# A change to a kernel

A Trainium2 kernel in raw Bass. Each change is traced through the code before it is run; then its result is given, and at the end why.

## The inputs

From the reference program:

~~~python
D_MODEL = 2048
BATCH = 1
SEQ = 256
DEPTH = 2
PLE_DIM = 256
EPS = 1e-6
QBLK = 128
NEG_INF = -1e30
BIG = 1e6
NSA_HEADS = 8
NSA_KV = 2
NSA_GROUP = NSA_HEADS // NSA_KV
NSA_HD = 128
CMP_STRIDE = 16
CMP_LEN = 2 * CMP_STRIDE
SEL_LEN = 64
SEL_TOPK = 16
WIN = 512
N_BRANCH = 3
DIFF_HEADS = 8
DIFF_QK = 64
DIFF_V = 2 * DIFF_QK
A_Q = NSA_HEADS * NSA_HD
A_KV = NSA_KV * NSA_HD
A_GATE = NSA_HEADS * N_BRANCH
B_QK = DIFF_HEADS * 2 * DIFF_QK
B_V = DIFF_HEADS * DIFF_V
ATTN_IN = A_Q + 6 * A_KV + A_GATE + 2 * B_QK + B_V
MIX_OUT = A_Q + B_V
LRU_W = D_MODEL
LRU_BLOCKS = 8
LRU_BW = LRU_W // LRU_BLOCKS
CONV_W = 4
LRU_C = 8.0
D_FF = -(-8 * D_MODEL // (3 * 256)) * 256
N_ATTN = (DEPTH + 1) // 2
N_REC = DEPTH // 2
kernel_name = "hybrid_nsa_diff_rglru_trunk"
~~~

The reference program's inputs, by name, type and shape:

~~~text
x: float32 [1, 256, 2048]
p: float32 [2, 1, 256, 256]
g_mix: float32 [2, 2048]
g_ffn: float32 [2, 2048]
g_ple: float32 [2, 2048]
g_final: float32 [2048]
w_in_attn: float32 [1, 2048, 5656]
cmp_pe_k: float32 [1, 32, 128]
cmp_w1_k: float32 [1, 32, 128, 128]
cmp_w2_k: float32 [1, 128, 128]
cmp_pe_v: float32 [1, 32, 128]
cmp_w1_v: float32 [1, 32, 128, 128]
cmp_w2_v: float32 [1, 128, 128]
diff_lq1: float32 [1, 64]
diff_lk1: float32 [1, 64]
diff_lq2: float32 [1, 64]
diff_lk2: float32 [1, 64]
diff_subln: float32 [1, 8, 128]
w_out_attn: float32 [1, 2048, 2048]
w_in_rec: float32 [1, 2048, 4096]
conv_w: float32 [1, 4, 2048]
conv_b: float32 [1, 2048]
lru_wa: float32 [1, 8, 256, 256]
lru_ba: float32 [1, 2048]
lru_wx: float32 [1, 8, 256, 256]
lru_bx: float32 [1, 2048]
lru_lambda: float32 [1, 2048]
w_out_rec: float32 [1, 2048, 2048]
w_ffn_gate: float32 [2, 2048, 5632]
w_ffn_up: float32 [2, 2048, 5632]
w_ffn_down: float32 [2, 5632, 2048]
w_ple_proj: float32 [2, 256, 2048]
w_ple_gate: float32 [2, 2048, 2048]
~~~

## The kernel

This version passes the check below. Parts that the changes do not touch are left out, as marked.

~~~python
from contextlib import ExitStack
import math
import numpy as np
import concourse.bass as bass
from concourse import mybir
F32 = mybir.dt.float32
F32R = mybir.dt.float32r
BF16 = mybir.dt.bfloat16
ALU = mybir.AluOpType
ACT = mybir.ActivationFunctionType
AX_X = mybir.AxisListType.X
P = 128
NT = 2
S = NT * P
D = 2048
KD = D // P
DFF = 5632
KF = DFF // P
CW = 512
# ... lines 20 to 22 left out
HEADS = 8
KVG = 4
HD = 128
NCMP = 15
CSTR = 16
DQK = 64
# ... lines 29 to 42 left out
X_PARTS = (0, 256, 512, 1024, 1536, 2048)
# ... lines 44 to 49 left out
    def __init__(self, name, evac, banks=0, split=False, moved=0):
        self.name, self.evac, self.banks, self.split = name, evac, banks, split
        self.moved = moved
class Phase:
    def __init__(self, name, pairs, slots, kinds, src, cols, weight, first_turn=None, loop=False,
                 gain=None, dst=None, norm=None, stat=None):
        self.name, self.pairs, self.slots, self.kinds = name, pairs, slots, kinds
        self.src, self.cols, self.weight, self.loop = src, cols, weight, loop
# ... lines 58 to 61 left out
def build_phases():
    resid = Kind("resid", "v", 2, True, moved=4)
    ph = []
    def attn(name, kinds, cols, first=False, slots=(8, 8)):
        ph.append(Phase(name, 1, slots, kinds, "B", cols, ("w_in_attn", "w_in_attn"),
                        first_turn=first, norm=0))
    qk = Kind("qk", "a", 2)
    vb = Kind("vb", "v")
# ... lines 70 to 100 left out
        p.slot0, p.v0, p.turn0, p.hi0 = slot, dict(va), turn, hi
# ... lines 102 to 112 left out
        b.before = a
# ... lines 114 to 118 left out
def evac_no(p, i, r):
    e = p.kinds[r].evac
    before = sum(k.evac == e for k in p.kinds[:r])
    return e, i * p.per_v[e] + (p.v0[e] + before + 1)
# ... lines 123 to 164 left out
AT_UNIT = [t for t in range(49, 76) if (t + 2) % 8 != 7] + [*range(81, 89)]
# ... lines 166 to 173 left out
def by_pool(phases):
    named = {q.name: q for q in phases}
    stretches = ((named["qk0"].slot0, named["out0"].slot0 + 4),)
    starts = [named[n].slot0 + j for n in ("ffn0", "ple0", "xb", "ffn1", "ple1") for j in (1, 3, 5)]
    return sorted([t for a, b in stretches for t in range(a, b) if t % 2] + starts)
def unit_at(t, lag):
    return AT_UNIT.index(t - lag) if t - lag in AT_UNIT else None
def trunk(nc, x, p, g_mix, g_ffn, g_ple, g_final, w_in_attn, cmp_pe_k, cmp_w1_k, cmp_w2_k,
# ... lines 182 to 186 left out
    pool_slots = by_pool(phases)
    ctx = ExitStack()
    with ctx:
# ... lines 190 to 193 left out
        def at(name, shape, dt, offset):
            return nc.alloc_sbuf_tensor_at(name, [P, *shape], dt, offset=offset)
# ... lines 196 to 206 left out
        sg = put("sg", [NT, CW])
# ... lines 208 to 226 left out
        ssqb = put("ssqb", [NT, HEADS])
        rstdb = put("rstdb", [NT, HEADS])
# ... lines 229 to 231 left out
        s_off = big + 2 * KD * S * 4
# ... lines 233 to 236 left out
        vrow = at("vrow", [3, P], F32, s_off + 28672)
        gmix = at("gmix", [P], F32, s_off + 28672 + 3 * P * 4)
        p_tok = at("p_tok", [2, NT, PLE], F32, s_off)
        qaT = at("qaT", [HEADS, S], F32, a_off)
        qbT = at("qbT", [HEADS, S], F32, a_off + 8192)
# ... lines 242 to 248 stand in the diff
        o_t = [at("o_t0", [4, S], F32, s_off + 20480), at("o_t1", [4, S], F32, s_off + 8192)]
        cmpT = at("cmpT", [4, S], F32, s_off + 24576)
        o_all = at("o_all", [NT, D], F32, s_off + 28672)
        w2 = at("w2", [2, HD], F32, s_off + 45056)
        lam_in = at("lam_in", [4, DQK], F32, s_off + 46080)
        cz = [at("cz_k", [2, 2, NCMP * CSTR], F32, s_off + 47104),
              at("cz_v", [2, 2, NCMP * CSTR], F32, s_off)]
        pc_T = at("pc_T", [2, 4, P], F32, s_off + 50944)
        vc = at("vc", [2, HD], F32, s_off + 55040)
        sc_s = at("sc_s", [16, 16], F32, s_off + 56064)
        gz = at("gz", [2, 2 * NCMP + 2], F32, s_off + 57088)
        z_q = at("z_q", [2, P], F32, pT_off)
        sel = at("sel", [32], F32, pT_off + 1024)
        prob = at("prob", [2, CW], F32, pT_off)
# ... lines 263 to 267 left out
        xbT = at("xbT", [KD, XPAD], F32, s_off)
        xc = at("xc", [KD, S], F32, s_off + KD * XPAD * 4)
        yT = at("yT", [KD, S], F32, s_off + KD * XPAD * 4 + KD * S * 4)
        i_t = at("i_t", [2, 2, S], F32, s_off + KD * XPAD * 4 + 2 * KD * S * 4)
        gf = at("gf", [D], F32, s_off)
        fin = at("fin", [NT, D], F32, s_off + 8192)
        ps = ctx.enter_context(nc.psum_tensor("ps", [P, 8, CW], F32))
        TP, EX = 4, 6
        def sem(name):
            return ctx.enter_context(nc.semaphore(name))
# ... lines 278 to 282 left out
        lo_pool = sem("lo_pool")
        evac = {"v": sem("evac_v"), "a": sem("evac_a")}
        turned, turn_hi, turn_used = sem("turned"), sem("turn_hi"), sem("turn_used")
# ... lines 286 to 291 left out
        p_turned, p_hi, p_ready = sem("p_turned"), sem("p_hi"), sem("p_ready")
        gcol_ready = sem("gcol_ready")
        ssq_ready, ms_ready, rms_ready, rstd_ready = (sem("ssq_ready"), sem("ms_ready"),
                                                      sem("rms_ready"), sem("rstd_ready"))
        dve_step = sem("dve_step")
        o_turned, o_hi, o_lo = sem("o_turned"), sem("o_hi"), sem("o_lo")
# ... lines 298 to 304 stand in the diff
        cz_ready, z_done, gelu_done, w2_done, kv_cmp = (sem("cz_ready"), sem("z_done"), sem("gelu_done"),
                                                        sem("w2_done"), sem("kv_cmp"))
        c_scored, c_shift, c_exp, c_prob = sem("c_scored"), sem("c_shift"), sem("c_exp"), sem("c_prob")
        c_T, c_Tr, c_pv, c_out = sem("c_T"), sem("c_Tr"), sem("c_pv"), sem("c_out")
        lam_dots, lam_exps = sem("lam_dots"), sem("lam_exps")
# ... lines 310 to 320 left out
        W = {"w_in_attn": w_in_attn[0], "w_out_attn": w_out_attn[0], "w_in_rec": w_in_rec[0],
# ... lines 322 to 328 left out
        W = {k: v.rearrange("(k p) n -> p k n", p=P) for k, v in W.items()}
# ... lines 330 to 353 left out
        sgT = sg[:].rearrange("p m c -> p (m c)").rearrange("p (k t) -> p k t", k=4)
        def low_of(q, t):
            if isinstance(t, int) and t in pool_slots:
                return lo_pool, pool_slots.index(t) + 1
            first = t if isinstance(t, int) else q.slot0 + q.per_slot
            return lo_ready, t + 1 - sum(n < first for n in pool_slots)
        def is_late(p, i, r):
            return not p.loop and is_moved(p, i, r) and 2 * i + r == 3
        def tiles_of(t, c):
            return t[:, slice(4 * c, 4 * c + 4) if isinstance(c, int) else bass.ds(4 * c, 4), :]
        def column(q, i, r):
            return i if q.loop else 2 * i + r
        def finished_at(q, i, r, j, prev):
            c = None
            if j == 0 and prev and prev[0].slots[prev[2]] <= 9:
                c = two_before(q, i, r)
# ... lines 370 to 380 stand in the diff
            def load_slot(q, i, r, j):
                t = slot_no(q, i, r, j)
                s = ring_place(t, j)
                k0, nk, c0, w = slot_shape(q, r, j)
                if not (isinstance(t, int) and t < NRING):
                    sp.wait_ge(*low_of(q, t - NRING))
                col = q.cols[r] + c0 + i * (CW if q.loop else 2 * CW)
                weight = q.weight[r].replace("gate", "proj") if is_proj(q, j) else q.weight[r]
                src = W[weight][:, k0:k0 + nk, bass.ds(col, w)]
                dst = raw[:, s, 0:nk * w].rearrange("p (k n) -> p k n", k=nk)
                sp.dma_start(dst, src).then_inc(raw_in[s], 16)
# ... lines 392 to 405 left out
            def load_x(n):
                cols = slice(X_PARTS[n], X_PARTS[n + 1])
                sp.dma_start(h[:, :, cols], x[0].rearrange("(m p) d -> p m d", p=P)[:, :, cols]
                             ).then_inc(x_in[n], 16)
            def load_gates(q, b):
                if b == 0:
                    sp.wait_ge(w_used, q.slot0)
                for n, w in enumerate((lru_wa, lru_wx)):
                    sp.dma_start(lru_w[:, n, b], w[0, b].rearrange("(k p) e -> p k e", p=P)).then_inc(lru_in[b], 16)
            def load_positions(kind, j):
                if kind and j == 0:
                    sp.wait_ge(vec_turned, 2)
                l = slice(4 * j, 4 * j + 4)
                sp.dma_start(w1[kind][:, l], (cmp_w1_k, cmp_w1_v)[kind][0][l].rearrange("l d e -> d l e")
                             ).then_inc(w1_in[kind], 16)
            def run_chunk(q, i, r, prev):
                for j in range(q.slots[r]):
                    if q.name == "qa" and r == 0 and j in X_AT:
                        load_x(X_AT[j])
                    load_slot(q, i, r, j)
                    if q.name == "qa" and r == 0 and j in VEC_AT:
# ... lines 427 to 431 left out
                if q.name == "qa" and r == 1:
                    sp.dma_start(w2[:, 0, :], cmp_w2_k[0]).then_inc(w2_in, 16)
                    sp.dma_start(w2[:, 1, :], cmp_w2_v[0]).then_inc(w2_in, 16)
                    for n, v in enumerate((diff_lq1, diff_lk1, diff_lq2, diff_lk2)):
                        sp.dma_start(lam_in[:, n, :], v[0].partition_broadcast(P)).then_inc(lam_in_sem, 16)
                if q.name == "out0" and i == 0 and r == 1:
                    sp.wait_ge(scored, 32)
# ... lines 439 to 441 left out
                if q.name == "ple1" and i == 0 and r == 1:
                    sp.wait_ge(w_used, q.slot0)
                    sp.dma_start(gf[:], g_final.partition_broadcast(P)).then_inc(gf_in, 16)
            def after(prev):
                parts, done = 0, {"v": 0, "a": 0}
                for m in range(NT):
                    for e, c0, c1 in FINAL[m]:
                        parts, done[e] = parts + 1, done[e] + 1
                        if e == "a":
                            continue
                        sp.wait_ge(fin_ready[e], done[e])
                        sp.dma_start(out[0].rearrange("(m p) d -> p m d", p=P)[:, m, c0:c1], fin[:, m, c0:c1]
# ... lines 454 to 457 left out
        def _(pool):
# ... lines 459 to 480 left out
            nc.gpsimd.memset(z_q[:], 0.0).then_inc(z_clear, 1)
            step(nc.gpsimd.memset(sel[:], 0.0))
            for q in range(NQ - 1):
                step(nc.gpsimd.affine_select(out=sel[:], in_=sel[:], compare_op=ALU.not_equal, fill=1.0,
                                             base=-32 * q, pattern=[[-1, 32]], channel_multiplier=1))
# ... lines 486 to 500 stand in the diff
                                        ALU.subtract).then_inc(lo_pool, 1)
        @block.scalar
        def _(act):
            def split_slot(q, i, r, j):
                t = slot_no(q, i, r, j)
# ... lines 506 to 511 left out
                if q.slots[r] == 4:
                    hi, _, src = gate_halves(s)
                    nc.scalar.activation(hi, src, ACT.Copy).then_inc(hi_ready, 1)
                    return
                nc.scalar.activation(w_hi[:, s, 0:n], raw[:, s, 0:n], ACT.Copy).then_inc(hi_ready, 1)
            def evacuate(q, i, r):
                kind = q.kinds[r].name
                if q.kinds[r].evac != "a" and kind != "ple":
# ... lines 520 to 523 left out
                for m in range(NT):
                    acc = ps[:, 2 * r + m, :]
                    rs = rstd[:, q.norm, m:m + 1]
                    if kind == "gate":
# ... lines 528 to 531 left out
                        ins = nc.scalar.activation(sg[:, m], acc, ACT.Silu, scale=rs)
                    elif kind == "ple":
                        if m == 0 and 2 * i + r > 0:
                            act.wait_ge(evac["v"], evac_no(q, i, r)[1] - 1)
                        if m == 0:
                            act.wait_ge(tiles_ready, moves_before(q, i, r))
                        ins = nc.scalar.activation(sg[:, m], acc, ACT.Sigmoid, scale=rs)
                    else:
                        if m == 0:
                            act.wait_ge(turned, turn_no(q, i, r))
                        ins = nc.scalar.activation(stage[:, m], acc, ACT.Copy if kind == "qk" else
                                                   ACT.Gelu_apprx_tanh, scale=rs)
                ins.then_inc(sg_ready if kind == "ple" else evac["a"], 1)
            def turn_split(dst, k0, t0, gain, bank=4, banks=(0, 1)):
                for b in banks:
                    act.wait_ge(turned, t0 + (b + 1))
                    for f in range(2):
                        o = dst[0][:, k0 + 2 * b + f, :] if isinstance(k0, int) else \
                            dst[0][:, bass.ds(k0 + (2 * b + f), 1), :]
                        src = ps[:, bank + b, f * S:(f + 1) * S]
                        if gain is None:
                            ins = nc.scalar.activation(o, src, ACT.Copy)
                        else:
                            ins = nc.scalar.activation(o, src, ACT.Copy, scale=gain(k0 + 2 * b + f))
# ... lines 556 to 579 left out
            def aftermath(q, i, r):
# ... lines 581 to 585 left out
                if q.stat is not None:
                    done = evac["v"], evac_no(q, i, r)[1]
# ... lines 588 to 627 left out
            def after(prev):
                q, i, r = prev
                for m in range(NT):
                    acc, rs = ps[:, 2 * r + m, :], rstd[:, q.norm, m:m + 1]
# ... lines 632 to 634 left out
                    else:
                        act.wait_ge(last_gate, 1)
                        act.wait_ge(evac["v"], evac_no(q, i, r)[1] - 1)
                    nc.scalar.activation(sg[:, m], acc, ACT.Sigmoid, scale=rs).then_inc(sg_ready, 1)
                    nc.scalar.activation(tiny[:, 13 + m:14 + m], ident[:, 0:1], ACT.Sqrt)
                    if m:
                        act.wait_ge(evac["v"], evac_no(q, i, r)[1])
# ... lines 642 to 649 left out
                done = 0
                for m in range(NT):
                    for e, c0, c1 in FINAL[m]:
                        if e == "a":
# ... lines 654 to 658 left out
                            act.wait_ge(fin_ready["a"], done)
                            act.dma_start(out[0].rearrange("(m p) d -> p m d", p=P)[:, m, c0:c1], fin[:, m, c0:c1]
                                          ).then_inc(stored, 16)
            def attention(t):
# ... lines 663 to 668 left out
                if t == AT_GATES:
                    act.wait_ge(turn_used, turn_no(named["gkvc"], 0, 1))
                    nc.scalar.activation(gates_sb[:], gates_sb[:], ACT.Sigmoid).then_inc(gates_ready, 1)
                if t in AT_ZCOPY:
# ... lines 673 to 675 left out
                    for q in range(NQ):
                        rows = slice(32 * q, 32 * q + 2 * NCMP)
                        ins = nc.scalar.activation(z_q[rows, kind], ps[rows, EX + kind, 0:HD], ACT.Copy)
                    ins.then_inc(z_copied, 1)
                if t - 1 in AT_ZSUM:
                    kind = AT_ZSUM.index(t - 1)
                    act.wait_ge(z_done, kind + 1)
# ... lines 683 to 696 left out
                if (u := unit_at(t, 2)) is not None:
# ... lines 698 to 702 left out
                    else:
                        hd, m = divmod(u - 16, NT)
                        o = probTd[:, hd, (0, P)[m]:(P, 3 * P)[m]]
                        n = P * (m + 1)
                    nc.scalar.activation(o, ps[:, TP + u % 2, 0:n], ACT.Copy).then_inc(pT_ready, 1)
# ... lines 708 to 714 left out
                for grp, heads in heads_at(t - 1):
                    for hd in heads:
                        act.wait_ge(o_done, 16 + hd + 1)
                        for m in range(NT):
# ... lines 719 to 721 left out
                            nc.scalar.activation(junk[:, 0:P], o_all[:, m, (HEADS + hd) * P:(HEADS + hd + 1) * P],
                                                 ACT.Square, accum_out=ssqb[:, m, hd:hd + 1]).then_inc(b_sq, 1)
# ... lines 724 to 728 left out
                for c in AT_OUT.get(t, ()):
                    if c < 2:
                        act.wait_ge(o_turned, c + 1)
                        act.wait_ge(w_used, named["vb"].slot0 + 8 + 2 * c + 2)
# ... lines 733 to 736 left out
            def griffin(t):
# ... lines 738 to 762 left out
                if t in AT_SPLIT:
                    g = AT_SPLIT[t]
                    act.wait_ge(r_h, g + 1)
                    act.wait_ge(w_used, named["out1"].slot0 - 8 + 2 * g + 2)
# ... lines 767 to 780 left out
        def _(dve):
# ... lines 782 to 787 left out
            def split_slot(q, i, r, j):
# ... lines 789 to 795 left out
                if q.slots[r] == 4:
                    hi, lo, src = gate_halves(s)
                    nc.vector.tensor_tensor(lo, src, hi.bitcast(F32), ALU.subtract).then_inc(lo_ready, 1)
# ... lines 799 to 801 left out
            def evacuate(q, i, r):
# ... lines 803 to 811 left out
                if kind == "gates":
                    nc.vector.tensor_copy(stage[0:2 * NGATE, 0, 0:S], ps[0:2 * NGATE, 2 * r, 0:S]
                                          ).then_inc(evac["v"], 1)
                    return
                if kind == "up":
                    dve.wait_ge(evac["a"], evac_no(q, i, 0)[1])
                if kind == "ple":
                    dve.wait_ge(sg_ready, 4 * (q.name == "ple1") + 2 * i + r + 1)
                for m in range(NT):
                    acc = ps[:, 2 * r + m, :]
# ... lines 822 to 846 left out
                ins.then_inc(evac["v"], 1)
            def turn_split(dst, k0, h0, gain, bank=4, banks=(0, 1)):
                for b in banks:
                    dve.wait_ge(turn_hi, h0 + (b + 1))
                    for f in range(2):
# ... lines 852 to 855 left out
                        src = ps[:, bank + b, f * S:(f + 1) * S]
                        if gain is None:
                            ins = nc.vector.tensor_tensor(lo, src, hi.bitcast(F32), ALU.subtract)
                        else:
                            ins = nc.vector.scalar_tensor_tensor(
                                out=lo, in0=src, scalar=gain(k0 + 2 * b + f), in1=hi.bitcast(F32),
                                op0=ALU.mult, op1=ALU.subtract)
                    ins.then_inc(turn_used, 1)
            def turn_tiles(q, i, r, c):
                dve.wait_ge(evac["v"], evac_no(q, i, r)[1])
                col = column(q, i, r)
                rows = stage[:] if q.loop else h[:, :, col * CW:(col + 1) * CW]
                src = rows.rearrange("p m (k d) -> p k m d", k=4)[:, :, :, 32 * c:32 * c + 32]
                dst = sgT[32 * c:32 * c + 32].rearrange("p k (m t) -> p k m t", m=NT)
                for a in range(4):
                    ins = nc.vector.transpose(dst[:, :, :, 32 * a:32 * a + 32], src[32 * a:32 * a + 32])
# ... lines 872 to 893 left out
            def aftermath(q, i, r):
# ... lines 895 to 901 left out
                elif banks:
                    for b in range(banks):
                        dve.wait_ge(turned, t0 + b + 1)
                        if k.name == "gates":
                            both = ps[:, TP + (t0 + b) % 2, 0:2 * NGATE]
                            rs = rstd[:, 0, b:b + 1]
                            step(nc.vector.tensor_scalar(gates_sb[:, b], both[:, 0:NGATE], rs, None, ALU.mult))
                            nc.vector.scalar_tensor_tensor(out=gates_sb[:, b], in0=both[:, NGATE:2 * NGATE], scalar=rs,
                                                           in1=gates_sb[:, b], op0=ALU.mult, op1=ALU.add
                                                           ).then_inc(turn_used, 1)
                            continue
# ... lines 913 to 925 stand in the diff
                        nc.vector.tensor_copy(o, src).then_inc(turn_used, 1)
                if k.name == "xb":
                    conv_tap(2 * i + r, 0)
                if q.stat is not None and col == 3:
                    mean_square(q.stat)
            def conv_tap(c, tap):
                if tap == 0:
                    dve.wait_ge(turn_used, named["xb"].turn0 + 2 * c + 2)
                else:
                    dve.wait_ge(conv_step, 1 + 4 * c + tap)
                for f in range(4 * c, 4 * c + 4):
                    src = xbT[:, f, 3 - tap:3 - tap + S]
                    w = vecT[:, 1, 16 * (3 - tap) + f:16 * (3 - tap) + f + 1]
                    if tap == 0:
                        ins = nc.vector.tensor_scalar(xc[:, f], src, w, vecT[:, 1, 64 + f:65 + f],
                                                      ALU.mult, ALU.add)
                    else:
                        ins = nc.vector.scalar_tensor_tensor(out=xc[:, f], in0=src, scalar=w, in1=xc[:, f],
                                                             op0=ALU.mult, op1=ALU.add)
                ins.then_inc(conv_step, 1)
            def run_chunk(q, i, r, prev):
# ... lines 947 to 949 left out
                for j in range(q.slots[r]):
# ... lines 951 to 963 left out
                    if q.norm == 3 or q.name == "out1":
                        griffin(slot_no(q, i, r, j) - NRING - named["xb"].slot0)
                    if q.name == "qa" and j == 2:
                        mean_square(0)
                    if j == (1 if prev[0].name == "vb" and prev[2] else 2 if is_late(*prev) else 3):
# ... lines 969 to 978 left out
                    if q.name == "ffn0" and isinstance(i, int) and r == 0 and j == 1:
                        dve.wait_ge(p_hi, 1)
                        for layer in range(2):
                            ins = nc.vector.tensor_tensor(
                                pT_lo[:, layer], ps[:, EX + layer, :].rearrange("p (k t) -> p k t", k=2),
# ... lines 984 to 989 left out
            def after(prev):
                q, i, r = prev
                n, c, stat = evac_no(q, i, r)[1], 3, q.stat
                cols = slice(c * CW, (c + 1) * CW)
                for m in range(NT):
# ... lines 995 to 999 left out
                    nc.vector.tensor_tensor(stage[:, m], ps[:, EX + m, :], sg[:, m], ALU.mult).then_inc(ple_step, 1)
                    dve.wait_ge(ple_step, 8 + NT * c + m + 1)
                    ins = nc.vector.tensor_tensor(h[:, m, cols], h[:, m, cols], stage[:, m], ALU.add)
                    if m:
                        ins.then_inc(evac["v"], 1)
                        dve.wait_ge(evac["v"], n)
# ... lines 1006 to 1022 left out
            def final_gain(c):
                cols = slice(c * CW, (c + 1) * CW)
                if c == 0:
                    dve.wait_ge(gf_in, 16)
                dve.wait_ge(evac["v"], evac_no(named["ple1"], c // 2, c % 2)[1])
# ... lines 1028 to 1058 left out
            def lambda_value():
# ... lines 1060 to 1062 left out
                step(nc.vector.memset(gcol[:, 0:HEADS], 1.0))
                step(nc.vector.tensor_scalar(gcol[:, HEADS:KD], vecT[:, 0, 96:104], 1.0 - LAM_INIT, None,
                                             ALU.mult))
            def window_halves(kind):
                dve.wait_ge(turn_used, named["kvsw"].turn0)
                for half in range(2):
                    for g in range(2):
                        src = cmpT[:, 2 * kind + g, CSTR * half:CSTR * half + NCMP * CSTR]
                        pe_l = vecT[:, 2, 32 * kind + CSTR * half:32 * kind + CSTR * (half + 1)]
                        ins = nc.vector.tensor_tensor(
                            cz[kind][:, half, g].rearrange("p (n l) -> p n l", l=CSTR),
                            src.rearrange("p (n l) -> p n l", l=CSTR),
                            pe_l.unsqueeze(1).to_broadcast([P, NCMP, CSTR]), ALU.add)
                ins.then_inc(cz_ready, 1)
            def compressed_shift():
                dve.wait_ge(c_scored, 1)
                for m in range(NT):
                    step(nc.vector.tensor_tensor(
                        sc_s[:, 8 * m:8 * m + 8, 0:NCMP],
                        ps[:, EX + 1, 128 * m:128 * m + 128].rearrange("p (a n) -> p a n", n=16)[:, :, 0:NCMP],
                        maskc[:, m, 0:NCMP].unsqueeze(1).to_broadcast([P, HEADS, NCMP]), ALU.add))
# ... lines 1084 to 1087 left out
            def compressed_weights():
                dve.wait_ge(c_exp, 1)
                step(nc.vector.tensor_reduce(csum[:, 1], sc_s[:, :, 0:NCMP], AX_X, ALU.add))
                for m in range(NT):
                    ins = nc.vector.tensor_tensor(
                        sc_s[:, 8 * m:8 * m + 8, 0:NCMP], sc_s[:, 8 * m:8 * m + 8, 0:NCMP],
                        validc[:, m, 0:NCMP].unsqueeze(1).to_broadcast([P, HEADS, NCMP]), ALU.mult)
# ... lines 1095 to 1101 left out
            def compressed_out(b):
                dve.wait_ge(c_pv, b + 1)
                for a in range(4):
                    mh = 4 * b + a
                    m, hd = divmod(mh, HEADS)
                    ins = nc.vector.tensor_scalar(o_all[:, m, hd * P:(hd + 1) * P],
                                                  ps[:, EX + 1, a * P:(a + 1) * P], csum[:, 3, mh:mh + 1],
                                                  None, ALU.mult)
                ins.then_inc(c_out, 1)
            def softmin_unit(u):
                dve.wait_ge(scored, u + 1)
                if u >= 2:
                    dve.wait_ge(pT_made, u - 1)
# ... lines 1115 to 1122 stand in the diff
            def weights_unit(u):
                dve.wait_ge(expd, u + 1)
                b, c4 = u % 2, u % 4
                step(nc.vector.reciprocal(coef[:, c4], esum[:, b]))
                if u < 16:
                    branch, hd = 1 + u // HEADS, u % HEADS
                    nc.vector.tensor_tensor(coef[:, c4], coef[:, c4], g3[:, :, hd, branch],
                                            ALU.mult).then_inc(prob_ready, 1)
                    return
                c0, c1 = unit_parts(u)
                n = c0.stop
                step(nc.vector.tensor_scalar(prob2[:, 0:n], prob[:, b, c1], coef[:, c4, 1:2], tiny[:, 5:6],
                                             ALU.mult, ALU.mult))
                nc.vector.scalar_tensor_tensor(out=prob[:, b, c0], in0=prob[:, b, c0], scalar=coef[:, c4, 0:1],
                                               in1=prob2[:, 0:n], op0=ALU.mult, op1=ALU.add
                                               ).then_inc(prob_ready, 1)
            def out_unit(v):
                dve.wait_ge(pv_done, v + 1)
                if v < 16:
                    dve.wait_ge(prob_ready, v + 1)
                    if v >= HEADS:
                        dve.wait_ge(o_done, v - HEADS + 1)
# ... lines 1145 to 1152 stand in the diff
                                                             in1=o, op0=ALU.mult, op1=ALU.add)
                    else:
                        o = o_all[:, m, (v - HEADS) * P:(v - HEADS + 1) * P]
                        ins = nc.vector.tensor_copy(o, acc)
                ins.then_inc(o_done, 1)
            def turn_out(c, part):
                dve.wait_ge(o_done, 16)
                dve.wait_ge(scored, 16)
                rows = slice(32 * part, 32 * part + 32)
                src = o_all[:, :, c * CW:(c + 1) * CW].rearrange("p m (k d) -> p k m d", k=4)[:, :, :, rows]
                dst = o_t[c][rows].rearrange("p k (m t) -> p k m t", m=NT)
                for a in range(4):
                    ins = nc.vector.transpose(dst[:, :, :, 32 * a:32 * a + 32], src[32 * a:32 * a + 32])
                if part == 3:
                    ins.then_inc(o_turned, 1)
            def norm_heads(g):
# ... lines 1169 to 1174 left out
                for hd in range(4 * g, 4 * g + 4):
                    for m in range(NT):
                        o = o_all[:, m, (HEADS + hd) * P:(HEADS + hd + 1) * P]
                        ins = nc.vector.tensor_scalar(o, o, rstdb[:, m, hd:hd + 1], None, ALU.mult)
                ins.then_inc(o_ready, 1)
            def attention(t):
# ... lines 1181 to 1191 left out
                if t == AT_W2:
                    dve.wait_ge(w2_done, 1)
                    nc.vector.tensor_copy(kcT[:, :, 0:NCMP],
                                          ps[:, EX, 0:2 * NCMP].rearrange("p (g n) -> p g n", g=2))
                    nc.vector.tensor_copy(vc[0:NCMP],
                                          ps[0:NCMP, EX, S:2 * S].rearrange("p (g d) -> p g d", g=2)
# ... lines 1198 to 1215 left out
                for grp, heads in heads_at(t):
                    for hd in heads:
                        out_unit(16 + hd)
# ... lines 1219 to 1230 left out
            def griffin(t):
# ... lines 1232 to 1253 left out
                if t in AT_PROD:
# ... lines 1255 to 1257 left out
                    dve.wait_ge(turn_used, named["yb"].turn0 + 2 * (g + 1))
# ... lines 1259 to 1266 left out
            nc.vector.tensor_copy(vecT[:, 0, 0:32], ps[:, EX, 0:32]).then_inc(vec_ready, 1)
# ... lines 1268 to 1275 left out
            nc.vector.tensor_copy(vecT[:].rearrange("p a b -> p (a b)")[:, 32:3 * P],
                                  ps[:, EX + 1, 32:3 * P]).then_inc(vec_ready, 1)
# ... lines 1278 to 1281 left out
        def _(pe):
            units_turned = 0
# ... lines 1284 to 1287 left out
            def transpose4(src, t0, tiles=4, first=None):
                if units_turned:
                    pe.wait_ge(pT_ready, units_turned)
                for f in range(tiles):
                    b = f // 2
                    if f % 2 == 0 and first is not None:
                        if t0 + b >= 4:
                            pe.wait_ge(turn_used, t0 + (b - 3))
                    elif f % 2 == 0:
                        pe.wait_ge(turn_used, t0 + (b - 1))
                    for m in range(NT):
                        bank = (t0 + b) % 2 if isinstance(t0, int) else b
# ... lines 1300 to 1303 left out
            def multiply_slot(q, i, r, j, rows=range(NT)):
                t = slot_no(q, i, r, j)
                s = ring_place(t, j)
                k0, nk, c0, w = slot_shape(q, r, j)
                pe.wait_ge(*low_of(q, t))
                if j == 0:
                    pre = two_before(q, i, r)
                    if pre:
                        e, n = evac_no(*pre)
                        pe.wait_ge(evac[e], n)
                ple_p = is_proj(q, j)
                if ple_p:
                    pe.wait_ge(p_ready, 1)
                    if 2 * i + r:
                        pe.wait_ge(evac["v"], evac_no(q, i, r)[1] - 1)
# ... lines 1319 to 1322 left out
                if q.first_turn and isinstance(i, int) and i == 0 and r == 0 and not ple_p:
# ... lines 1324 to 1329 left out
                    elif q.before and q.name != "out0":
                        pe.wait_ge(turn_used, turn_no(*c) + j % 2 + 1)
                    else:
                        pe.wait_ge(turn_used, src_turn0(q) + bank_of_ktile(q, j) + 1)
# ... lines 1334 to 1357 left out
            def turn(q, i, r):
# ... lines 1359 to 1363 left out
                pe.wait_ge(evac[e], n)
                t0 = turn_no(q, i, r)
                banks_turned = t0 + k.banks
                if k.name == "gates":
                    for m in range(NT):
                        pe.wait_ge(turn_used, t0 + m - 1)
# ... lines 1370 to 1377 left out
            def run_chunk(q, i, r, prev):
# ... lines 1379 to 1384 left out
                for j in () if late else range(0 if prev else 6, q.slots[r]):
# ... lines 1386 to 1390 left out
                    if q.norm == 3 or q.name == "out1":
                        griffin(slot_no(q, i, r, j) - named["xb"].slot0)
                    if q.name == "out0" and i == 1 and r == 1 and j == 5:
                        pe.wait_ge(p_in, 32)
                        pe.wait_ge(o_done, 24)
                        for layer in range(2):
                            for k in range(2):
                                for m in range(NT):
                                    ins = nc.tensor.transpose(
                                        ps[:, EX + layer, k * S + m * P:k * S + (m + 1) * P],
# ... lines 1401 to 1404 left out
            def compress(kind, part):
                pe.wait_ge(w1_in[kind], 16 * 8)
                pe.wait_ge(cz_ready, kind + 1)
                for l in range(16 * part, 16 * part + 16):
                    x30 = cz[kind][:, l // CSTR].rearrange("p g (n l) -> p g n l", l=CSTR)[:, :, :, l % CSTR]
                    q = l % NQ
                    ins = nc.tensor.matmul(ps[32 * q:32 * q + 2 * NCMP, EX + kind, 0:HD], x30, w1[kind][:, l],
# ... lines 1412 to 1414 left out
            def compress_sum(kind):
                pe.wait_ge(sel_ready, 1)
                pe.wait_ge(z_copied, kind + 1)
                nc.tensor.matmul(ps[:, EX + kind, S:S + 2 * NCMP], z_q[:, kind], sel[:, 0:2 * NCMP],
                                 start=True, stop=True).then_inc(z_done, 1)
            def compress_out():
                pe.wait_ge(w2_in, 32)
                pe.wait_ge(gelu_done, 2)
                nc.tensor.matmul(ps[:, EX, 0:2 * NCMP], w2[:, 0], gz[:, 0, 0:2 * NCMP], start=True, stop=True)
                for g in range(2):
                    ins = nc.tensor.matmul(ps[0:NCMP, EX, S + g * HD:S + (g + 1) * HD],
                                           gz[:, 1, g * NCMP:(g + 1) * NCMP], w2[:, 1], start=True, stop=True)
                ins.then_inc(w2_done, 1)
            def compressed_scores(m):
                pe.wait_ge(kv_cmp, 1)
                for hd in range(HEADS):
                    mh = HEADS * m + hd
                    ins = nc.tensor.matmul(ps[:, EX + 1, 16 * mh:16 * mh + NCMP], qaT[:, hd, m * P:(m + 1) * P],
                                           kcT[:, hd // KVG, 0:NCMP], start=True, stop=True)
                if m == NT - 1:
                    ins.then_inc(c_scored, 1)
            def compressed_turn(b):
# ... lines 1437 to 1439 left out
                for a in range(4):
                    ins = nc.tensor.transpose(ps[0:NCMP, EX, a * P:(a + 1) * P], sc_s[:, 4 * b + a, 0:NCMP],
                                              ident[:])
                ins.then_inc(c_T, 1)
            def compressed_value(b):
# ... lines 1445 to 1447 left out
                for a in range(4):
                    g = ((4 * b + a) % HEADS) // KVG
                    ins = nc.tensor.matmul(ps[:, EX + 1, a * P:(a + 1) * P], pc_T[0:NCMP, b % 2, a],
                                           vc[0:NCMP, g], start=True, stop=True)
                ins.then_inc(c_pv, 1)
            def score_unit(u):
                if u:
                    pe.wait_ge(softmin, u)
                else:
                    pe.wait_ge(c_Tr, 4)
# ... lines 1458 to 1469 stand in the diff
                                           kT[:, u // HEADS, (u % HEADS) // KVG, 0:(m + 1) * P],
                                           start=True, stop=True)
                ins.then_inc(scored, 1)
            def turn_unit(u):
                nonlocal units_turned
                units_turned += 1
                pe.wait_ge(prob_ready, u + 1)
                pe.wait_ge(turn_used, banks_turned)
                if u >= 2:
                    pe.wait_ge(pT_ready, u - 1)
                for b in range(3 if u < 16 else u % NT + 1):
                    ins = nc.tensor.transpose(ps[:, TP + u % 2, b * P:(b + 1) * P],
# ... lines 1482 to 1488 stand in the diff
                    val = [vtok[:, v // HEADS, m, c:c + HD] for m in range(NT)]
                    pt = probT[:, v % 2]
                else:
                    pe.wait_ge(pT_ready, 16 + NT * (v - 15))
                    val = [vb_tok[:, m, (v - 16) * P:(v - 15) * P] for m in range(NT)]
                    pt = probTd[:, v - 16]
                    pe.wait_ge(evac["v"], named["vb"].v0["v"] + (v - 16) // 4 + 1)
                if v == 0:
                    pe.wait_ge(c_out, 4)
                elif v <= 20:
# ... lines 1499 to 1505 stand in the diff
                                 ).then_inc(pv_done, 1)
            def attention(t):
                nonlocal banks_turned
                for kind in range(2):
                    if AT_Z[kind] <= t < AT_Z[kind] + 2:
# ... lines 1511 to 1527 left out
                for grp, heads in heads_at(t):
                    for hd in heads:
                        value_unit(16 + hd)
                for c in AT_OUT.get(t, ()):
                    if c < 2:
                        continue
# ... lines 1534 to 1537 left out
            def griffin(t):
                n, off = divmod(t - AT_GATE, 4)
# ... lines 1540 to 1545 left out
                else:
                    pe.wait_ge(evac["v"], named["xb"].v0["v"])
                for g in range(2):
                    for e in range(2):
                        for k in range(2):
                            ins = nc.tensor.matmul(ps[:, EX + g, e * S:(e + 1) * S],
# ... lines 1552 to 1554 left out
            def turn_x(n):
                pe.wait_ge(x_in[n], 16)
                c0, c1 = X_PARTS[n:n + 2]
                transpose4(lambda m, f: h[:, m, c0 + f * P:c0 + (f + 1) * P], c0 // S, tiles=(c1 - c0) // P,
                           first=START_BANKS[c0 // CW % 2] + c0 % CW // S)
# ... lines 1560 to 1562 left out
            nc.tensor.transpose(ps[:, EX, 0:32], gmix[0:32], ident[0:32, 0:32]).then_inc(vec_turned, 1)
# ... lines 1564 to 1566 left out
            for j in range(6):
                multiply_slot(named["qa"], 0, 0, j)
# ... lines 1569 to 1616 left out
~~~

## The check

Each version is built for the chip and then run in the instruction-level simulator with its race detector on. The run must end, and the outputs must be finite and agree with the reference within bounds. A version can fail by a data race, a semaphore race, a deadlock, NaN or inf, wrong values, a read of memory that it has not written, or a refusal by the build. The simulator fills memory that was never written with NaN and refuses most reads of bytes that still belong to an earlier tile.

## Change 1, to the kernel above

~~~diff
--- before.py
+++ after.py
@@ -242,7 +242,7 @@
         w1 = [at("w1_k", [32, HD], F32, a_off + 16384),
               at("w1_v", [32, HD], F32, s_off + 28672)]
         probTd = at("probTd", [HEADS, 3 * P], F32, a_off + 16384)
-        kz = [at("kz_a", [4, 2, S], F32, s_off), at("kz_b", [2, 2, S], F32, s_off + 24576)]
+        kb = at("kb", [HEADS, S], F32, s_off)
         vtok = at("vtok", [2, NT, 2 * HD], F32, s_off + 8192)
         vb_tok = at("vb_tok", [NT, 2 * CW], F32, s_off + 12288)
         kT = at("kT", [2, 2, S], F32, s_off + 20480)
@@ -298,7 +298,6 @@
         ple_step = sem("ple_step")
         w1_in, w2_in, lam_in_sem = [sem("w1_in_k"), sem("w1_in_v")], sem("w2_in"), sem("lam_in")
         gates_ready = sem("gates_ready")
-        kz_clear = sem("kz_clear")
         scored, softmin, expd, prob_ready = sem("scored"), sem("softmin"), sem("expd"), sem("prob_ready")
         pT_made, pT_ready, pv_done, o_done = sem("pT_made"), sem("pT_ready"), sem("pv_done"), sem("o_done")
         sel_ready, z_clear, z_part, z_copied = (sem("sel_ready"), sem("z_clear"), sem("z_part"), sem("z_copied"))
@@ -370,11 +369,8 @@
             elif j == 8 and q.slots[r] > 9:
                 c = prev
             return c if c is not None and is_moved(*c) and not is_late(*c) else None
-        def kz_pair(g):
-            return kz[0][:, g:g + 2] if g < 4 else kz[1][:] if g == 4 else \
-                sg[:].rearrange("p h (c t) -> p h c t", c=2)
-        def kz_of(hd):
-            return kz_pair(hd // 2 * 2)[:, hd % 2]
+        def value_place(v):
+            return (EX + 1, 0 if v < 13 else S) if v < 20 else (EX + 1 - v % 2, 0)
         block = ctx.enter_context(nc.Block())
         @block.sync
         def _(sp):
@@ -486,15 +482,7 @@
             nc.gpsimd.affine_select(out=sel[:], in_=sel[:], compare_op=ALU.not_equal, fill=1.0,
                                     base=-32 * (NQ - 1), pattern=[[-1, 32]], channel_multiplier=1
                                     ).then_inc(sel_ready, 1)
-            clears = [(g, z) for g in (0, 2, 4, 6) for z in range(2)]
-            for n, t in enumerate(pool_slots):
-                if clears and n:
-                    g, z = clears.pop(0)
-                    pool.wait_ge(z_done, 2)
-                    pool.wait_ge(lo_pool, n)
-                    rows = slice(DQK, P) if z == 0 else slice(0, DQK)
-                    nc.gpsimd.memset(kz_pair(g)[rows, :, z, :], 0.0).then_inc(kz_clear, 1)
-                    pool.wait_ge(kz_clear, n)
+            for t in pool_slots:
                 s = ring_place(t, t)
                 pool.wait_ge(hi_ready, t + 1)
                 nc.gpsimd.tensor_tensor(w_lo[:, s, :], raw[:, s, :], w_hi[:, s, :].bitcast(F32),
@@ -913,13 +901,10 @@
                         src = ps[:, TP + (t0 + b) % 2, :].rearrange("p (f t) -> p f t", f=2)
                         c = 4 * r + 2 * b
                         g = 4 * (q.name == "qk1") + 2 * b
-                        if k.name == "qk" and q.name != "qa" and r == 1:
-                            for z, rows in enumerate((slice(0, DQK), slice(DQK, P))):
-                                ins = nc.vector.tensor_copy(kz_pair(g)[rows, :, z, :], src[rows])
-                            ins.then_inc(turn_used, 1)
-                            continue
+                        if q.name == "qk0" and (r, b) == (1, 0):
+                            dve.wait_ge(z_done, 2)
                         o = {"qa": lambda: qaT[:, c:c + 2],
-                             "qk0": lambda: qbT[:, g:g + 2], "qk1": lambda: qbT[:, g:g + 2],
+                             "qk0": lambda: (qbT, kb)[r][:, g:g + 2], "qk1": lambda: (qbT, kb)[r][:, g:g + 2],
                              "gkvc": lambda: cmpT[:, 2 * b:2 * b + 2], "kvsw": lambda: kT[:, r],
                              "xb": lambda: xbT[:, 8 * i + c:8 * i + c + 2, 3:3 + S],
                              "yb": lambda: yT[:, 8 * i + c:8 * i + c + 2]}[q.name]()
@@ -1115,8 +1100,9 @@
                 for n, cols in enumerate(unit_parts(u)):
                     m = n if u < 16 else u % NT
                     mask = maskd[:].rearrange("p b t -> p (b t)")[:, (0, P)[m]:(P, 3 * P)[m]]
+                    score = ps[:, EX, cols] if u < 16 else ps[:, EX + n, 0:cols.stop - cols.start]
                     ins = nc.vector.tensor_tensor_reduce(
-                        out=prob[:, u % 2, cols], in0=ps[:, EX, cols], in1=mask,
+                        out=prob[:, u % 2, cols], in0=score, in1=mask,
                         scale=-(HD if u < 16 else DQK) ** -0.5, scalar=BIGF,
                         op0=ALU.add, op1=ALU.min, accum_out=nmax[:, u % 2, n:n + 1])
                 ins.then_inc(softmin, 1)
@@ -1145,8 +1131,8 @@
                     else:
                         dve.wait_ge(c_out, 4)
                 for m in range(NT):
-                    acc = ps[:, EX + 1, m * P:(m + 1) * P] if v < 20 else \
-                        ps[:, EX + 1 - v % 2, m * P:(m + 1) * P]
+                    bank, c0 = value_place(v)
+                    acc = ps[:, bank, c0 + m * P:c0 + (m + 1) * P]
                     if v < 16:
                         o = o_all[:, m, (v % HEADS) * P:(v % HEADS + 1) * P]
                         ins = nc.vector.scalar_tensor_tensor(out=o, in0=acc, scalar=coef[:, v % 4, m:m + 1],
@@ -1458,12 +1444,12 @@
                 if u in (0, 16, 24):
                     pe.wait_ge(turn_used, banks_turned)
                 if u >= 16:
-                    pe.wait_ge(kz_clear, 8)
                     hd, m = divmod(u - 16, NT)
                     n = (m + 1) * P
-                    nc.tensor.matmul(ps[:, EX, 0:2 * n].rearrange("p (c t) -> p c t", c=2),
-                                     qbT[:, hd, m * P:(m + 1) * P], kz_of(hd)[:, :, 0:n],
-                                     start=True, stop=True).then_inc(scored, 1)
+                    for half, rows in enumerate((slice(0, DQK), slice(DQK, P))):
+                        ins = nc.tensor.matmul(ps[:, EX + half, 0:n], qbT[rows, hd, m * P:(m + 1) * P],
+                                               kb[rows, hd, 0:n], start=True, stop=True)
+                    ins.then_inc(scored, 1)
                     return
                 for m, cols in enumerate(unit_parts(u)):
                     ins = nc.tensor.matmul(ps[:, EX, cols], qaT[:, u % HEADS, m * P:(m + 1) * P],
@@ -1482,7 +1468,7 @@
                                               prob[:, u % 2, b * P:(b + 1) * P], ident[:])
                 ins.then_inc(pT_made, 1)
             def value_unit(v):
-                bank = EX + 1 if v < 20 else EX + 1 - v % 2
+                bank, c0 = value_place(v)
                 if v < 16:
                     pe.wait_ge(pT_ready, v + 1)
                     c = ((v % HEADS) // KVG) * HD
@@ -1499,7 +1485,7 @@
                     pe.wait_ge(o_done, v)
                 else:
                     pe.wait_ge(o_done, v - 1)
-                o = ps[:, bank, :]
+                o = ps[:, bank, c0:c0 + S]
                 nc.tensor.matmul(o[:, 0:P], pt[:, 0:P], val[0], start=True, stop=True)
                 nc.tensor.matmul(o[:, P:S], pt[:, P:2 * P], val[0], start=True, stop=False)
                 nc.tensor.matmul(o[:, P:S], pt[:, 2 * P:3 * P], val[1], start=False, stop=True
~~~

### Trace

1. The hunks in order.
- H1: `kz_a`/`kz_b` give way to `kb` [8, 256] fp32 at `s_off`.
- H2: semaphore `kz_clear` goes.
- H3: `kz_pair`/`kz_of` go; `value_place(v)` returns a PSUM bank and a column.
- H4: GpSimd loses the zero memsets and its waits on `z_done`, `lo_pool`, `kz_clear`.
- H5: VectorE copies the turned keys whole into `kb[:, g:g+2]`; new `dve.wait_ge(z_done, 2)`.
- H6: `softmin_unit` reads `ps[:, EX + n, ...]` for u >= 16.
- H7: `out_unit` reads through `value_place`.
- H8: `score_unit` for u >= 16 issues two 64-row matmuls into banks `EX` and `EX + 1`.
- H9, H10: `value_unit` writes `ps[:, bank, c0:c0 + S]`.

2. Space of `kb`: 8 × 256 × 4 = 8192 bytes, `s_off` to `s_off + 8192`, ending where `vtok` starts. `kz_a` was 4 × 2 × 256 × 4 = 8192 at the same place, so nothing grows.

3. Who writes `kb` before the first read? qk0 with r = 1 writes heads 0..3 (g = 0, 2), qk1 writes heads 4..7 (g = 4, 6), all 128 partitions. The read for head 0 is u = 16, for head 4 u = 24; both carry `pe.wait_ge(turn_used, banks_turned)` under `u in (0, 16, 24)`. The update of `banks_turned` is printed in `turn` as `t0 + k.banks`.

4. Earlier tenant: `cz_v` [2, 2, 240] covers bytes 0..3840 of `s_off`, read by the `compress` matmuls. Heads 0..3 of `kb` cover 0..4096. The first copy waits `z_done >= 2`, raised by `compress_sum(1)` after `z_copied`; the copy with b = 1 follows that wait on the same queue. Later tenant `p_tok` is loaded behind `sp.wait_ge(scored, 32)`. The write-after-read is closed by the new wait.

5. Can that wait hang? GpSimd waited for `z_done >= 2` before its second pool slot, which lies early in qk0, and the old VectorE path had no such wait. Now VectorE waits in the aftermath of qk0 r = 1, later in slot count than qk0's second odd slot. `AT_Z` and `AT_ZSUM` are left out; the old wait shows `z_done` reaching 2 without any later weight slot.

6. Waits removed with H4: `lo_pool >= n` and `kz_clear >= n` separated the memsets from the subtracts. Where those waits stood, successive subtracts write different ring places and read the same partitions they write; `hi_ready` still gates each. No remaining wait names `kz_clear`, since H8 drops the last one.

7. Legality of H8: `qbT[64:128]` and `kb[64:128]` both start at partition 64, the output at partition 0. The Trainium skill, "TensorE: Matmul & The Clock Gate", requires the row tile position to match the operands' start partition, which holds. The two row tiles write different banks, 6 and 7, which meets the rule in the Trainium skill, "PSUM — Partial Sum Buffer", that different row tiles may not access the same bank at the same time. Width n is 128 or 256, inside a bank.

8. Values: the old product against zero-padded keys gave columns 0:n for the first half and n:2n for the second; `weights_unit` uses `n = c0.stop`, so c0 = 0:n and c1 = n:2n. H6 reads bank 6 then bank 7 at `0:n` into the same `prob` columns. The arithmetic agrees.

9. New use of bank 7. It also holds value outputs: v < 13 at columns 0:256, v = 13..19 at 256:512, v >= 20 even at bank 7, odd at bank 6, columns 0:256. Columns are disjoint from scores only for v = 13..19. The same PSUM page warns that two engines on one bank and quadrant collide even at disjoint columns, so the bank must be ordered, not just the bytes.

10. Timing. `AT_UNIT` drops t = 53, 61, 69 ((t + 2) % 8 = 7): indices 0..3 = 49..52, 4..10 = 54..60, 11..17 = 62..68, 18..23 = 70..75, 24..31 = 81..88. So u = 16 is scored at t = 67 at lag 0. The printed ScalarE lag for `pT_ready` is 2; the value lag is in left-out lines. The constant 13 fits lag 3: at t = 67, `unit_at(67, 3)` = index of 64 = 13, at 68 it is 14, at 69 (no score) it is 15. With v = 12 at t = 66, its read must finish before score 16 writes bank 7 columns 0:128.

11. Waits of score 16: `softmin >= 16` and `turn_used >= banks_turned`; no wait on `o_done` or `pv_done`. VectorE's `out_unit(12)` reads bank 7 columns 0:256. If `value_unit(13)` precedes `score_unit(16)` on TensorE, its `o_done >= 13` covers that read. But `out_unit(13)`, released by `pv_done >= 14`, then reads bank 7 columns 256:512 while score 16's second matmul writes bank 7 columns 0:128. The only printed link is `softmin >= 16`, which covers it only if `out_unit(13)` stood before `softmin_unit(15)` on VectorE.

12. The other order: score 16 precedes `value_unit(13)`. Then nothing printed from `o_done` stands before score 16, and `out_unit(12)` is covered only through VectorE position before `softmin_unit(15)`. Next, `value_unit(13)` waits `pT_ready >= 14` and `o_done >= 13`, then writes bank 7 columns 256:512, while `softmin_unit(16)`, released by `scored >= 17`, reads bank 7 columns 0:128. `value_unit` has no wait on `softmin`. `o_done >= 13` comes from `out_unit(12)`, which cannot imply `softmin_unit(16)` unless placed after it, and that placement puts `out_unit(12)` itself behind score 16, which has then overwritten the bytes it reads. Both branches leave a TensorE write and a VectorE read of bank 7 unordered.

13. The order inside the two `attention(t)` bodies is left out. An intervening `turn_unit` waits `prob_ready >= u + 1` for an older unit, and links only VectorE work issued before that `weights_unit`. At t = 68 the same pattern repeats with score 17, value 14, `out_unit(13)` and `softmin_unit(17)`.

14. v = 16..19 write bank 7 columns 256:512 with `o_done >= v`; if they run between t = 76 and 80, score 24 needs their reads done and has no `o_done` wait printed. v = 20..23 write columns 0:256 of banks 7 and 6 and wait neither on `softmin`; bank 6 was already shared in that way, while bank 7 last read by `softmin_unit(31)` is new: `pT_ready >= 16 + 2(v - 15)` is 26 only for v = 20, and whether its `o_done >= 20` covers that read depends on `heads_at`, which is left out. Written-bits: each value group's matmuls are consecutive on TensorE with no score `start=True` between them, so accumulation holds.

15. Weighing. Space, first reads, operand legality and values close. The open fault is bank 7 shared from t = 67 by score matmuls, value matmuls, `softmin_unit` and `out_unit`, with the change separating them by columns and adding no semaphore. Left-out ordering could cover some pairs, but the printed waits leave at least one TensorE write against a VectorE read of bank 7 in each order traced. A hang at the new `z_done` wait ranks below. The forecast is a PSUM bank conflict near units 13 to 17.

Verdict before the run: it fails with a data race (chance of passing: 24 in 100).

### Result

The version failed with a data race.

~~~text
PsumBankConflict: PSUM bank conflict (core 0): PE WRITE(ps) and the earlier DVE READ(ps) both use PSUM bank 7, partitions 0-31, and nothing orders them: the earlier instruction is DVE instruction #321 and engine PE is only synchronized with DVE instructions through #319.
Prior Instruction I-4653 : DVE TensorScalarPtr out=[dt.float32@o_all_97_set+2944:[[4096, 128], [1, 128]]] in=[dt.float32@ps_set+3968:[[4096, 128], [1, 128]], dt.float32@coef_70_set+7:[[8, 128], [1, 1]], dt.float32@o_all_97_set+2944:[[4096, 128], [1, 128]]] op0=AluOpType.mult reverse0=False op1=AluOpType.add reverse1=False apply_transpose=False is_tensor_scalar_addr=False is_scalar_tensor_tensor=True is_tensor_tensor_scan=False negate_second_output=False  update:S[o_done]++1
Current Instruction I-8376 :  PE Matmult out=[dt.float32@ps_set+3584:[[4096, 128], [1, 128]]] in=[dt.float32@kb_90_set+131328:[[2048, 64], [1, 128]], dt.float32@qbT_86_set+131328:[[2048, 64], [1, 128]]] start_tensor_calc=True stop_tensor_calc=True tile_size=(64, 128) tile_position=(64, 0)  update:S[scored]++1
~~~

## Trying a fix

Step 15 found the unordered sharing of bank 7. DVE #321 is `out_unit(15)`, m = 1, at column 384; I-8376 is score 18's second half, at column 0. `bank EX + half` set it off. Keeping scores in `EX` separates every such pair; different row tiles then need a completion wait between them.

~~~diff
--- before.py
+++ after.py
@@ -299,4 +299,5 @@
         w1_in, w2_in, lam_in_sem = [sem("w1_in_k"), sem("w1_in_v")], sem("w2_in"), sem("lam_in")
         gates_ready = sem("gates_ready")
+        half_scored = sem("half_scored")
         scored, softmin, expd, prob_ready = sem("scored"), sem("softmin"), sem("expd"), sem("prob_ready")
         pT_made, pT_ready, pv_done, o_done = sem("pT_made"), sem("pT_ready"), sem("pv_done"), sem("o_done")
@@ -1101,7 +1102,6 @@
                     m = n if u < 16 else u % NT
                     mask = maskd[:].rearrange("p b t -> p (b t)")[:, (0, P)[m]:(P, 3 * P)[m]]
-                    score = ps[:, EX, cols] if u < 16 else ps[:, EX + n, 0:cols.stop - cols.start]
                     ins = nc.vector.tensor_tensor_reduce(
-                        out=prob[:, u % 2, cols], in0=score, in1=mask,
+                        out=prob[:, u % 2, cols], in0=ps[:, EX, cols], in1=mask,
                         scale=-(HD if u < 16 else DQK) ** -0.5, scalar=BIGF,
                         op0=ALU.add, op1=ALU.min, accum_out=nmax[:, u % 2, n:n + 1])
@@ -1448,6 +1448,10 @@
                     n = (m + 1) * P
                     for half, rows in enumerate((slice(0, DQK), slice(DQK, P))):
-                        ins = nc.tensor.matmul(ps[:, EX + half, 0:n], qbT[rows, hd, m * P:(m + 1) * P],
+                        ins = nc.tensor.matmul(ps[:, EX, half * n:(half + 1) * n],
+                                               qbT[rows, hd, m * P:(m + 1) * P],
                                                kb[rows, hd, 0:n], start=True, stop=True)
+                        if half == 0:
+                            ins.then_inc(half_scored, 1)
+                            pe.wait_ge(half_scored, u - 15)
                     ins.then_inc(scored, 1)
                     return
~~~

Scores no longer touch bank 7, so scores 16 to 31 cannot meet `out_unit` or `value_unit` there, while `softmin` and `scored` order bank 6 as before the change. The two halves fill at most 512 columns, and `half_scored` reaches u - 15 at each first half, so its wait cannot hang. One semaphore replaces the dropped `kz_clear`. The remaining risk is a fault after score 18 that the first stop hid, such as one over `kb`; it weighs little. Chance of passing: 88 in 100.

The patched version passed the check.

The run confirms that with no score in bank 7 the conflict is gone and the run ends; the patched version was not run on a chip. It cures the fault, and the 64-row matmuls and `kb` stay. It gives up the overlap of the two halves, which `half_scored` puts one after the other. `value_place` still moves values 13 to 19 to columns 256:512, now without need.

## Why change 1 failed

The rule comes from the Trainium skill, "PSUM — Partial Sum Buffer": two engines on one bank and quadrant collide even at disjoint columns. Before the change these scores stayed in bank `EX`, and `value_unit` waited on `o_done` before rewriting bank 7, whereas `score_unit` waits on `softmin`. A chip would be harmed when the two overlap in time: status 1004 and wrong reads (not run).

The trace in hindsight. Steps 9 and 11 decided it: a score write against an `out_unit` read of bank 7, with no `o_done` wait. The units were wrong.

Step 12, "Both branches leave a TensorE write and a VectorE read of bank 7 unordered", is not borne out: scores 16 and 17 and values 13 to 15 came earlier and were not reported. Its first branch rests on step 11's "covers it only if", which is too narrow: `softmin_unit(16)` waits for `scored >= 17`, so an `out_unit(13)` that stands behind it on VectorE is ordered after score 16. Step 15's "in each order traced" falls with it. Since the run reported no such pair, step 13's repeat at t = 68, with score 17 and value 14, is not borne out. Step 15, "near units 13 to 17", holds for the read, `out_unit(15)`, and misses the score, unit 18, by one.

Steps 10 to 14 rested on the left-out `attention(t)` order; lag 3 was a guess. The patched version keeps the `z_done` wait, which settles step 5 in the simulator, and has no scores in bank 7, so step 14's sharing of bank 7 is absent.

To carry over. When a change adds a matmul output to a PSUM bank that another engine still reads, separate columns give no protection. Check that each new write is ordered, by a wait or a chain of waits, against every read of that bank and quadrant by another engine, including the last unit of the older stream.
